# A change to a kernel

A Trainium2 kernel in Tile for eight cores. Each change is traced through the code before it is run; then its result is given, and at the end why.

## The inputs

From the reference program:

~~~python
D_MODEL = 1024
BATCH = 1
SEQ = 256
DEPTH = 2
HEAD_DIM = 64
D_MIX = D_MODEL
DN_HEADS = 6
DN_WIDTH = DN_HEADS * HEAD_DIM
FX_HEADS = 6
FX_WIDTH = FX_HEADS * HEAD_DIM
POOL_GROUPS = 4
POOL_WIDTH = D_MIX - DN_WIDTH - FX_WIDTH
POOL_GROUP_DIM = POOL_WIDTH // POOL_GROUPS
POOL_WINDOWS = (2, 4, 8, 16)
CONV_WIDTH = 4
DN_CHUNK = 64
FX_BLOCK = 128
D_FF = 2816
N_EXPERTS = 8
TOP_K = 2
D_FF_EXPERT = 1536
N_DENSE = (DEPTH + 1) // 2
N_MOE = DEPTH // 2
EPS = 1e-6
N_IN = 4 * DN_WIDTH + 2 * DN_HEADS + 3 * FX_WIDTH + FX_HEADS + POOL_WIDTH
kernel_name = 'hybrid_deltanet_fox_pool_moe'
F32 = jnp.float32
_drawn_inputs = setup_float32
def setup_float32(seed: int = 0) -> dict:
    key = jax.random.key(0)
    ks = list(jax.random.split(key, 32))
    counter = [0]
    def nk():
        counter[0] += 1
        return ks[counter[0] - 1]
    def nrm(shape, scale):
        return scale * jax.random.normal(nk(), shape, F32)
    def gain(shape):
        return 1.0 + nrm(shape, 0.05)
    L = DEPTH
    x = nrm((BATCH, SEQ, D_MODEL), 1.0)
    norm1 = gain((L, D_MODEL))
    w_in = nrm((L, D_MODEL, N_IN), D_MODEL ** -0.5)
    dn_conv = nrm((L, CONV_WIDTH, 3 * DN_WIDTH), CONV_WIDTH ** -0.5)
    dn_a_log = jnp.log(jax.random.uniform(nk(), (L, DN_HEADS), F32, 1.0, 16.0))
    dt0 = jnp.exp(jax.random.uniform(nk(), (L, DN_HEADS), F32, math.log(1e-3), math.log(1e-1)))
    dn_dt_bias = dt0 + jnp.log(-jnp.expm1(-dt0))
    dn_onorm = gain((L, HEAD_DIM))
    fx_qnorm = gain((L, HEAD_DIM))
    fx_knorm = gain((L, HEAD_DIM))
    fx_f_bias = 2.0 + nrm((L, FX_HEADS), 0.5)
    pool_w = nrm((L, POOL_GROUPS, POOL_GROUP_DIM, POOL_GROUP_DIM), POOL_GROUP_DIM ** -0.5)
    pool_scale = 1.0 + nrm((L, POOL_WIDTH), 0.1)
    w_out = nrm((L, D_MIX, D_MODEL), 0.5 * D_MIX ** -0.5)
    norm2 = gain((L, D_MODEL))
    ffn_gate = nrm((N_DENSE, D_MODEL, D_FF), D_MODEL ** -0.5)
    ffn_up = nrm((N_DENSE, D_MODEL, D_FF), D_MODEL ** -0.5)
    ffn_down = nrm((N_DENSE, D_FF, D_MODEL), 0.5 * D_FF ** -0.5)
    router = nrm((N_MOE, D_MODEL, N_EXPERTS), D_MODEL ** -0.5)
    moe_gate = nrm((N_MOE, N_EXPERTS, D_MODEL, D_FF_EXPERT), D_MODEL ** -0.5)
    moe_up = nrm((N_MOE, N_EXPERTS, D_MODEL, D_FF_EXPERT), D_MODEL ** -0.5)
    moe_down = nrm((N_MOE, N_EXPERTS, D_FF_EXPERT, D_MODEL), 0.5 * D_FF_EXPERT ** -0.5)
    return {'x': x, 'norm1': norm1, 'w_in': w_in, 'dn_conv': dn_conv, 'dn_a_log': dn_a_log,
            'dn_dt_bias': dn_dt_bias, 'dn_onorm': dn_onorm, 'fx_qnorm': fx_qnorm, 'fx_knorm': fx_knorm,
            'fx_f_bias': fx_f_bias, 'pool_w': pool_w, 'pool_scale': pool_scale, 'w_out': w_out,
            'norm2': norm2, 'ffn_gate': ffn_gate, 'ffn_up': ffn_up, 'ffn_down': ffn_down,
            'router': router, 'moe_gate': moe_gate, 'moe_up': moe_up, 'moe_down': moe_down}
def setup_float32(seed=0):
    import zlib
    import numpy as np
    out = dict(_drawn_inputs(seed))
    spreads = {}
    factors = {'fx_qnorm': 3.781, 'fx_knorm': 3.669}
    for name, (base, spread) in spreads.items():
        noise = np.random.default_rng([zlib.crc32(name.encode()), seed]).standard_normal(out[name].shape)
        drawn = base * np.exp(spread * noise) if base else spread * noise
        out[name] = __import__('jax').numpy.asarray(drawn.astype(out[name].dtype))
    for name, factor in factors.items():
        out[name] = (out[name] * factor).astype(out[name].dtype)
    return out
def setup_inputs():
    return {k: jnp.asarray(v).astype(jnp.bfloat16) for k, v in setup_float32(0).items()}
~~~

## The kernel

This version passes the check below. Parts that the changes do not touch are left out, as marked.

~~~python
import contextlib
import concourse.bass as bass
from concourse import mybir
F32 = mybir.dt.float32
BF = mybir.dt.bfloat16
I32 = mybir.dt.int32
AF = mybir.ActivationFunctionType
OP = mybir.AluOpType
AX = mybir.AxisListType
ET = mybir.EngineType
GROUPS = [list(range(8))]
AX8 = ("core_a", "core_b", "hbm")
EPS = 1e-6
NEG = -1.0e30
CLAMP = 40.0
LNEXP = "natural_log_exp_and_others"
def input_shard_spec():
    return {
        "w_out": (None, None, AX8),
        "ffn_gate": (None, None, AX8),
        "ffn_up": (None, None, AX8),
        "ffn_down": (None, AX8, None),
        "router": (None, AX8, None),
        "moe_gate": (None, AX8, None, None),
        "moe_up": (None, AX8, None, None),
        "moe_down": (None, AX8, None, None),
    }
def kernel(tc, ins, outs):
    nc = tc.nc
    with (
        tc.sbuf_pool(name="const", bufs=1) as cp,
        tc.sbuf_pool(name="work", bufs=1) as wp,
        tc.psum_pool(name="psum", bufs=2) as pp,
        nc.allow_low_precision("bf16 operands with fp32 accumulation"),
    ):
        with tc.manual_schedule(engines={ET.PE, ET.Activation, ET.DVE, ET.Pool}):
            _body(tc, nc, ins, outs[0], cp, wp, pp)
def _body(tc, nc, ins, out, cp, wp, pp):
    V, A, G, PE, SP = nc.vector, nc.scalar, nc.gpsimd, nc.tensor, nc.sync
    mm = PE.matmul
    def ct(shape, dt, name):
        return cp.tile(shape, dt, name=name)
    def wt(shape, dt, name, bufs=1):
        return wp.tile(shape, dt, name=name, tag=name, bufs=bufs)
    def ps(tag, shape, dt=F32):
        return pp.tile(shape, dt, name="ps_" + tag, tag=tag, bufs=1 if tag in ("c0", "c1") else 2)
    def rng(v, lo, hi):
        return nc.s_assert_within(v, lo, hi, skip_runtime_bounds_check_because="function of the core index in range(8)")
    def off(eng):
        pid = eng.partition_id()
        is6 = rng(eng.snap((pid * 43) >> 8), 0, 1)
        is7 = rng(eng.snap((pid + 1) >> 3), 0, 1)
        h = rng(eng.snap(pid - is6 - is7), 0, 5)
        return pid, is6, is7, h
    def spin(n, rhs=None, tag="pj"):
        w = 512 if rhs is None else 256
        p = ps(tag, [128, 512])
        for i in range(n):
            mm(p[:, 0:w], lhsT=warm[:, 0:128], rhs=warm[:] if rhs is None else rhs,
               start=True, stop=True)
# ... lines 61 to 66 left out
    xtok = cp.tile([128, 2, 1024], BF, name="xtok", tag="ag", bufs=3)
# ... lines 68 to 71 left out
    for l in range(2):
        W3.append(cp.tile([128, 8, 3, 128], BF, name=f"W3_{l}", tag=f"W3_{l}"))
# ... lines 74 to 76 left out
    def load_wab(l, e):
        e.dma_start(out=wab[:, l, :, 0:12], in_=wv[l][:, :, 1536:1548])
        e.dma_start(out=wab[:, l, :, 12:18], in_=wv[l][:, :, 2700:2706])
# ... lines 80 to 83 left out
    def load_pb3():
      for j, nm in enumerate(("dn_dt_bias", "dn_a_log", "fx_f_bias")):
        SP.dma_start(out=pb3[64:70, j, :], in_=ins[nm].rearrange("l h -> (l h)").unsqueeze(0).to_broadcast([6, 12]))
    pid, is6, is7, h = off(SP)
    def load_w3(l, b):
        if b == 0:
            o1 = h * 64 + is6 * (2706 - 320) + is7 * 128
            o2 = h * 64 + 1548 + is6 * (2770 - 1868) + is7 * 128
        else:
            o1 = h * 64 + 384 * b
            o2 = h * 64 + 1548 + 384 * b
        SP.dma_start(out=W3[l][:, :, b, 0:64], in_=wv[l][:, :, bass.ds(rng(SP.snap(o1), 0, 2898), 64)])
        SP.dma_start(out=W3[l][:, :, b, 64:128], in_=wv[l][:, :, bass.ds(rng(SP.snap(o2), 0, 2898), 64)])
    def load_w4(l):
        SP.dma_start(out=W4[l][:, :, 0:64], in_=wv[l][:, :, bass.ds(h * 64 + 1152, 64)])
# ... lines 99 to 104 left out
    G.memset(stag[:], 0.0)
    G.memset(stag[0:4, 0:64], 1.0)
    SP.dma_start(out=stag[0:2, 64:128], in_=ins["fx_qnorm"][:, :])
    SP.dma_start(out=stag[2:4, 64:128], in_=ins["fx_knorm"][:, :])
    SP.dma_start(out=stag[4:6, 0:64], in_=ins["dn_onorm"][:, :])
    SP.dma_start(out=stag[6:8, :], in_=ins["pool_scale"][:, bass.ds(is7 * 128, 128)])
    SP.dma_start(out=stag[8:10, :], in_=ins["norm1"][:, bass.ds(pid * 128, 128)])
    SP.dma_start(out=stag[10:12, :], in_=ins["norm2"][:, bass.ds(pid * 128, 128)])
    pw0 = ct([128, 2, 64], BF, "pw0")
    SP.dma_start(out=pw0[:], in_=ins["pool_w"][:, bass.ds(is7 * 2, 2)].rearrange("l g c d -> (g c) l d"))
    Wrb = ct([128, 8], BF, "Wrb")
    SP.dma_start(out=Wrb[:], in_=ins["router"][0])
    Wo = ct([128, 2, 8, 128], BF, "Wo")
    def load_wo(l):
        wo = ins["w_out"][l]
        SP.dma_start(out=Wo[0:64, l, 0:6, :], in_=wo[0:384, :].rearrange("(k p) c -> p k c", p=64))
        SP.dma_start(out=Wo[64:128, l, 0:6, :], in_=wo[384:768, :].rearrange("(k p) c -> p k c", p=64))
        SP.dma_start(out=Wo[:, l, 6:8, :], in_=wo[768:1024, :].rearrange("(k p) c -> p k c", p=128))
    load_wo(0)
    Wg = ct([128, 8, 352], BF, "Wg")
    Wu = ct([128, 8, 352], BF, "Wu")
    Wd = ct([128, 3, 1024], BF, "Wd")
    SP.dma_start(out=Wg[:], in_=ins["ffn_gate"][0].rearrange("(k p) c -> p k c", p=128))
    SP.dma_start(out=Wu[:], in_=ins["ffn_up"][0].rearrange("(k p) c -> p k c", p=128))
    SP.dma_start(out=Wd[:, 0:2, :], in_=ins["ffn_down"][0, 0:256, :].rearrange("(k p) c -> p k c", p=128))
    SP.dma_start(out=Wd[0:96, 2, :], in_=ins["ffn_down"][0, 256:352, :])
    load_wab(1, SP)
    load_w4(1)
    for b in (1, 0, 2):
        load_w3(1, b)
    load_wo(1)
    Mg = ct([128, 8, 1536], BF, "Mg")
    Mu = ct([128, 8, 1536], BF, "Mu")
    Md = ct([128, 12, 1024], BF, "Md")
    mg = ins["moe_gate"][0, 0].rearrange("(k p) c -> p k c", p=128)
    mu = ins["moe_up"][0, 0].rearrange("(k p) c -> p k c", p=128)
    md = ins["moe_down"][0, 0].rearrange("(k p) c -> p k c", p=128)
    def load_moe(k):
        SP.dma_start(out=Mg[:, k:k + 2, :], in_=mg[:, k:k + 2, :])
        SP.dma_start(out=Mu[:, k:k + 2, :], in_=mu[:, k:k + 2, :])
    SP.dma_start(out=Mg[:, 0:2, :], in_=mg[:, 0:2, :])
    def load_moe_mid():
        V.memset(Mg[0:1, 2:6:2, 0:1], 0.0)
        V.memset(Mu[0:1, 2:6:2, 0:1], 0.0)
        load_moe(2)
        load_moe(4)
    def load_moe_rest():
        V.memset(Mg[0:1, 6, 0:1], 0.0)
        V.memset(Mu[0:1, 0:8:6, 0:1], 0.0)
        V.memset(Md[0:1, 0:12:4, 0:1], 0.0)
        SP.dma_start(out=Mu[:, 0:2, :], in_=mu[:, 0:2, :])
        load_moe(6)
        for k in range(0, 12, 4):
            SP.dma_start(out=Md[:, k:k + 4, :], in_=md[:, k:k + 4, :])
    spin(5)
    io_i = ct([128, 128], F32, "io_i")
    G.iota(io_i[:], pattern=[[1, 128]], base=0, channel_multiplier=0, allow_small_or_imprecise_dtypes=True)
    io_p = ct([128, 1], I32, "io_p")
    G.iota(io_p[:], pattern=[[0, 1]], base=0, channel_multiplier=1)
    epst = ct([128, 1], F32, "epst")
    G.memset(epst[:], EPS)
    R = slice(64, 70)
    clampt = ct([128, 1], F32, "clampt")
    G.memset(clampt[:], CLAMP)
    e6 = ct([70, 6], F32, "e6")
    G.memset(e6[R, :], 1.0)
    G.affine_select(out=e6[R, :], in_=e6[R, :], pattern=[[-1, 6]], compare_op=OP.is_equal,
                    fill=0.0, base=0, channel_multiplier=1)
    keep = ct([70, 256], BF, "keep")
    G.memset(keep[R, :], 1.0)
    TLF = ct([128, 128], F32, "TLF")
    xrow = ct([128, 3, 256], F32, "xrow")
    bcol = ct([128, 1], F32, "bcol")
    G.memset(bcol[:], 0.0)
    for t in (TLF,):
        G.memset(t[:], 0.0)
        G.memset(t[R, :], 1.0)
    onesr = ct([128, 128], F32, "onesr")
    G.memset(onesr[:], 1.0 / (16 * 1024))
    onesh = ct([128, 128], BF, "onesh")
    G.memset(onesh[:], 1.0 / (16 * 1024))
    tab = ct([128, 4, 8], F32, "tab")
    G.memset(tab[:], 0.0)
    G.memset(tab[:, 0, 0:6], 1.0)
    G.memset(tab[64:128, 1, :], 1.0)
    G.memset(tab[:, 1, 7:8], 1.0)
    G.memset(tab[:, 2, 7:8], 1.0)
    G.memset(tab[64:128, 3, 7:8], 1.0)
    bd = ct([128, 128], BF, "bd")
    G.memset(bd[:], 0.0)
    G.memset(bd[0:64, 0:64], 1.0)
    G.memset(bd[64:128, 64:128], 1.0 / 64)
    bd2 = ct([64, 64], BF, "bd2")
    G.memset(bd2[:], 1.0 / 64)
    G.memset(xrow[:], 0.0)
    ones16 = ct([128, 16], BF, "ones16")
    G.memset(ones16[:], 1.0)
    io_pf = ct([128, 1], F32, "io_pf")
    V.tensor_copy(io_pf[:], io_p[:])
    ident = ct([128, 128], BF, "ident")
    V.tensor_scalar(ident[:], io_i[:], io_pf[:], None, OP.is_equal)
    identf = ct([128, 128], F32, "identf")
    V.tensor_scalar(identf[:], io_i[:], io_pf[:], None, OP.is_equal)
    jb = ct([128, 8], I32, "jb")
    jf = ct([128, 8], F32, "jf")
    for i, sh in enumerate((1, 4)):
        V.tensor_scalar(jb[:, i:i + 1], io_p[:], sh, None, OP.arith_shift_right)
    V.tensor_copy(jf[:, 0:2], jb[:, 0:2])
    def rsqrt(o, i, scale=1.0, post=-0.5):
        A.activation(o, i, AF.Ln, bias=epst[0:o.shape[0], :], scale=scale)
        A.activation(o, o, AF.Exp, scale=post)
    xT0 = cp.tile([128, 8, 256], BF, name="xT0", tag="ag", bufs=3)
    lmask = ct([128, 3, 128], BF, "lmask")
    for i, b in enumerate((2, 16)):
        vi = wt([128, 128], F32, "vi", 2)
        G.iota(vi[:], pattern=[[1, 128 // b], [0, b]], base=0, channel_multiplier=0,
               allow_small_or_imprecise_dtypes=True)
        G.tensor_scalar(lmask[:, 2 - 2 * i, :], vi[:], jf[:, i:i + 1], None, OP.is_equal)
    gT = ct([128, 8], F32, "gT")
    pg0 = ps("pj", [128, 8], BF)
    PE.transpose(pg0[:], stg0[:], ident[0:8, 0:8])
    V.tensor_copy(gT[:], pg0[:])
    junk = cp.tile([128, 8, 128], BF, name="junk", tag="agh", bufs=4)
    ss0 = ct([128, 2], F32, "ss0")
    for b in range(2):
        A.activation(junk[:].rearrange("p a b -> p (a b)"), xtok[:, b, :], AF.Square, accum_out=ss0[:, b:b + 1])
    rsqrt(ss0[:], ss0[:], 1.0 / 1024)
    stgA = ct([24, 64], BF, "stgA")
    for q, tag in enumerate(("c0", "c1", "fx", "pj")):
        if q == 2:
            V.tensor_copy(stgA[:], stga[:, bass.ds(hv * 64, 64)])
        px = ps(tag, [128, 2, 256], BF)
        for b in range(2):
            for k in range(2):
                PE.transpose(px[:, k, 128 * b:128 * b + 128],
                             xtok[:, b, (2 * q + k) * 128:(2 * q + k + 1) * 128], ident[:])
        for k in range(2):
            kk = 2 * q + k
            if kk not in (5, 7):
                V.tensor_scalar(xT0[:, kk, :], px[:, k, :], gT[:, kk:kk + 1], None, OP.mult)
            else:
                A.activation(xT0[:, kk, :], px[:, k, :], AF.Copy, scale=gT[:, kk:kk + 1])
    def w4_cols(l):
        for j, (c0, s0) in enumerate(((hv, 0), (hv + 6, 1), (hv + 12, 2))):
            V.tensor_copy(W4[l][:, :, 64 + s0:70:3], wab[:, l, :, bass.ds(c0, 1)].to_broadcast([128, 8, 2]))
    cdiag = ct([64, 24, 64], BF, "cdiag")
    sA_ = ct([64, 24], F32, "sA_")
    def conv_cols():
        p = ps("sx", [64, 24], BF)
        PE.transpose(p[:], stgA[:], ident[0:24, 0:24])
        return p
    def conv_diags(l):
        for b in (1, 0, 2):
            conv_diag(l, b)
    def conv_diag(l, b):
        r = b * 8 + l * 4
        t = l * 12 + b
        G.tensor_tensor(cdiag[:, r:r + 4, :], ident[0:64, 0:64].unsqueeze(1).to_broadcast([64, 4, 64]),
                        sA_[:, t:t + 10:3].unsqueeze(2).to_broadcast([64, 4, 64]), OP.mult)
    pcc = conv_cols()
    spin(2)
    dg = wt([128, 2, 128], F32, "dg")
    for b in range(2):
        V.tensor_scalar(dg[:, b, :], identf[:], ss0[:, b:b + 1], 16.0 * 1024, OP.mult, OP.mult)
    V.tensor_copy(sA_[:], pcc[:])
    conv_diag(0, 1)
    w4_cols(0)
    def ecol(i):
        return e6[R, i:i + 1]
    rc_ = ct([70, 16], F32, "rc_")
    def rcol(i):
        return rc_[R, i:i + 1]
    V.tensor_tensor(rcol(0), ecol(0), ecol(3), OP.add)
    V.tensor_tensor(rcol(1), ecol(1), ecol(4), OP.add)
    V.tensor_scalar(rcol(2), rcol(0), 2.0, -1.0, OP.mult, OP.add)
    V.tensor_scalar(rcol(3), rcol(1), -1.0, 1.0, OP.mult, OP.add)
    V.scalar_tensor_tensor(rcol(10), ecol(2), -1.0, ecol(5), OP.mult, OP.subtract)
    V.tensor_scalar(rcol(8), ecol(0), -1.0, None, OP.mult)
    V.tensor_copy(rcol(9), ecol(3))
    V.tensor_tensor(rcol(15), ecol(3), ecol(4), OP.add)
    V.tensor_copy(bcol[R, :], ecol(4))
    fb = ct([70, 1], F32, "fb")
    V.tensor_tensor(fb[R, :], ecol(5), ecol(4), OP.subtract)
    mP = ct([128, 128], BF, "mP")
    mF = ct([128, 128], BF, "mF")
    sel = ct([128, 4], F32, "sel")
    hsel = sel[:, 0:1]
    psel = ct([128, 1], F32, "psel")
    nhsel = ct([128, 1], F32, "nhsel")
    def scan_consts():
        V.tensor_scalar(mP[:], io_i[:], io_pf[:], NEG, OP.is_lt, OP.mult)
        V.tensor_scalar(keep[R, :], keep[R, :], rcol(3), None, OP.mult)
    def sel_consts():
        V.tensor_copy(sel[:], tab[:, :, bass.ds(pidv, 1)].rearrange("p a o -> p (a o)"))
    def attn_consts():
        V.tensor_scalar(psel[:], hsel, -1.0, 1.0, OP.mult, OP.add)
        V.tensor_scalar(nhsel[:], hsel, -0.5, None, OP.mult)
        V.tensor_scalar(mF[:], io_i[:], io_pf[:], NEG, OP.is_gt, OP.mult)
    def more_consts():
        V.tensor_scalar(TLF[R, :], TLF[R, :], ecol(5), None, OP.mult)
    pr0 = ps("fx", [128, 256])
    for b in range(2):
        mm(pr0[:, 128 * b:128 * b + 128], lhsT=onesr[:], rhs=dg[:, b, :], start=True, stop=True)
    r0 = wt([128, 256], F32, "r")
    A.copy(r0[:], pr0[:])
    def first_r():
        return r0
    win = ct([128, 1], F32, "win")
    ic16 = ct([128, 16], F32, "ic16")
    icnt = ct([128, 256], F32, "icnt")
    pt6 = ct([70, 6], F32, "pt6")
    ea = ct([70, 2], F32, "ea")
    def head_params():
        V.tensor_copy(pt6[R, :], pb3[R, :, :].rearrange("p j (l h) -> p (j l) h", l=2)[:, :, bass.ds(hv, 1)].rearrange("p a o -> p (a o)"))
        V.tensor_scalar(rc_[R, 4:6], pt6[R, 0:2], rcol(0), None, OP.mult)
        V.scalar_tensor_tensor(rc_[R, 4:6], pt6[R, 4:6], rcol(10), rc_[R, 4:6], OP.mult, OP.add)
        A.activation(ea[R, :], pt6[R, 2:4], AF.Exp)
    def window():
        V.tensor_scalar(win[:], sel[:, 1:2], 2.0, 2.0, OP.mult, OP.add)
        V.scalar_tensor_tensor(win[:], sel[:, 2:3], 4.0, win[:], OP.mult, OP.add)
        V.scalar_tensor_tensor(win[:], sel[:, 3:4], 8.0, win[:], OP.mult, OP.add)
    def counts():
        V.tensor_scalar(ic16[:], io_i[:, 0:16], 1.0, win[:], OP.add, OP.min)
        V.reciprocal(ic16[:], ic16[:])
    def rscales(l):
        G.tensor_scalar(rcol(11 + l), ea[R, l:l + 1], ecol(0), -1.0, OP.mult, OP.mult)
        G.tensor_scalar(rcol(6 + l), ea[R, l:l + 1], ecol(3), -1.0, OP.mult, OP.mult)
        G.tensor_tensor(rcol(6 + l), rcol(6 + l), fb[R, :], OP.add)
    def masks():
        G.tensor_tensor(lmask[:, 1, :], lmask[:, 0, :], lmask[:, 2, :], OP.subtract)
        same16 = wt([128, 128], BF, "same16")
        G.tensor_copy(same16[:], lmask[:, 0, :])
        G.tensor_tensor(lmask[:, 0, :], ident[:], lmask[:, 2, :], OP.subtract)
        G.tensor_scalar(lmask[:, 2, :], same16[:], -1.0, 1.0, OP.mult, OP.add)
    sT = ct([128, 12], F32, "sT")
    pls_ = ct([128, 2], F32, "pls_")
    onq = ct([64, 2], F32, "onq")
    res0 = ct([128, 256], F32, "res0")
    pw = ct([128, 2, 128], BF, "pw")
    def pool_consts():
        G.tensor_copy(icnt[:], ic16[:, 15:16].to_broadcast([128, 256]))
        G.tensor_copy(icnt[:, 0:16], ic16[:])
    def late_params():
        p = ps("sx", [128, 12], BF)
        PE.transpose(p[:], stag[0:12, :], ident[0:12, 0:12])
        A.copy(sT[:], p[:])
        G.tensor_scalar(sT[:, 0:2], sT[:, 0:2], 0.125, None, OP.mult)
        G.tensor_scalar(onq[:], sT[0:64, 4:6], hsel[0:64, :], None, OP.mult)
        G.tensor_scalar(pls_[:], sT[:, 6:8], psel[:], None, OP.mult)
    def residual():
        pidp = PE.partition_id()
        pr = ps("c0", [128, 256])
        for b in range(2):
            mm(pr[:, b * 128:(b + 1) * 128], lhsT=xtok[:, b, bass.ds(pidp * 128, 128)], rhs=ident[:],
               start=True, stop=True)
        A.copy(res0[:], pr[:])
    io1 = ct([128, 128], F32, "io1")
    tri = ct([128, 128], BF, "tri")
    onesb = ct([128, 128], BF, "onesb")
    Wr = ct([128, 8], F32, "Wr")
    def moe_consts():
        G.tensor_scalar(io1[:], io_i[:], 1.0, None, OP.add)
        G.tensor_scalar(tri[:], io_i[:], io_pf[:], None, OP.is_ge)
        G.memset(onesb[:], 1.0)
        G.tensor_copy(Wr[:], Wrb[:])
    def exchange(sends, name):
        with multi([d for d, *_ in sends]) as send:
            for d, src, kind, pat in sends:
                send(d, src, kind, pat)
    @contextlib.contextmanager
    def multi(dsts):
        with tc.collective(replica_groups=GROUPS, shared_outs=[d[:] for d in dsts], sems=len(dsts)) as cc:
            sems, pend = list(cc.sems), []
            def send(d, src, kind, pat):
                sem = sems.pop(0)
                inc = cc.remote_dma_broadcast_einops(d[:], src, remote_sem=sem, **{kind: pat})
                pend.append((sem, inc, d))
            def wait():
                for sem, inc, d in pend:
                    cc.wait_inc(sem, inc, acquire=[d[:]])
                pend.clear()
            send.wait = wait
            yield send
            wait()
    def agtile(name):
        return cp.tile([128, 8, 256], BF, name=name, tag="ag", bufs=3)
    def allgather(src, name):
        dst = agtile(name)
        exchange([(dst, src, "repeat", "R p f -> S p R f")], name)
        return dst
    def share_x(res, gcol, name):
        xs = wt([128, 256], BF, "xs")
        V.tensor_scalar(xs[:], res[:], gcol, None, OP.mult)
        sq = wt([128, 256], BF, "sqs")
        A.activation(sq[:], res[:], AF.Square)
        p = ps("fx", [16, 256])
        mm(p[:], lhsT=ones16[:], rhs=sq[:], start=True, stop=True)
        ssr = wt([16, 256], BF, "ssr")
        V.tensor_copy(ssr[:], p[:])
        spin(3)
        spin(8, xs[:])
        dst = agtile(name)
        ssa = wt([128, 256], BF, "ssa")
        exchange([(dst, xs[:], "repeat", "R p f -> S p R f"),
                  (ssa, ssr[:], "repeat", "R p f -> S (R p) f")], name)
        return dst, ssa
    def row_rms(ssa):
        p = ps("fx", [128, 256])
        mm(p[:], lhsT=onesh[:], rhs=ssa[:], start=True, stop=True)
        r = wt([128, 256], F32, "r")
        rsqrt(r[:], p[:])
        return r
    D = slice(0, 64)
    H = slice(64, 128)
    JB = ((0, 256, 0), (256, 128, 128))
    def mixer(l, xT, rfun):
        pad = wt([128, 3, 260], BF, "pad")
        G.memset(pad[:, :, 0:4], 0.0)
        t4 = wt([70, 256], F32, "t4")
        rx = wt([70, 256], F32, "rx")
        ra = wt([70, 256], F32, "ra")
        sz = wt([64, 256], F32, "sz")
        gz = wt([64, 256], F32, "gz")
        qk = wt([128, 2, 256], BF, "qk")
        vT = wt([128, 256], BF, "vT")
        val = wt([70, 256], F32, "val")
        XR, XL, XLb = (xrow[:, i, :] for i in range(3))
        pj = {}
        def proj(b, tag):
            pj[b] = ps(tag, [128, 256])
            for k in range(8):
                mm(pj[b][:], lhsT=W3[l][:, k, b, :], rhs=xT[:, k, :], start=(k == 0), stop=(k == 7))
        def scaled(b):
            V.tensor_tensor(pad[:, b, 4:260], pj[b][:], r[:], OP.mult)
        pc = {}
        sk = wt([64, 256], F32, "sk")
        sv = wt([64, 256], F32, "sv")
        sq = wt([64, 256], F32, "sq")
        def conv(b, tag):
            pc[b] = ps(tag, [64, 256])
            for tau in range(4):
                mm(pc[b][:], lhsT=cdiag[:, b * 8 + l * 4 + tau, :], rhs=pad[D, b, 1 + tau:257 + tau],
                   start=(tau == 0), stop=(tau == 3))
        def sig(t, i, src=None):
            A.activation(t, t if src is None else src, AF.Ln if i == 1 else AF.Exp, **(
                dict(bias=1.0) if i == 1 else dict(scale=-1.0)))
        def clamped(t, b):
            V.tensor_scalar(t, pc[b][:], -CLAMP, None, OP.max)
        pj[1] = ps("pj", [128, 256])
        for k in range(8):
            if l and k == 4:
                r = rfun()
            mm(pj[1][:], lhsT=W3[l][:, k, 1, :], rhs=xT[:, k, :], start=(k == 0), stop=(k == 7))
        if l == 0:
            r = rfun()
        if l == 0:
            head_params()
        scaled(1)
        G.tensor_copy(qk[H, 1, :], pad[H, 1, 4:260])
        if l == 0:
            conv_diag(0, 0)
            rscales(0)
            conv_diag(0, 2)
            scan_consts()
        p4 = ps("pj", [70, 256])
        for k in range(8):
            mm(p4[:], lhsT=W4[l][:, k, :], rhs=xT[:, k, :], start=(k == 0), stop=(k == 7))
        V.tensor_tensor(t4[:], p4[:], r[0:70, :], OP.mult)
        ra_ops = [(lambda: A.activation(ra[R, :], t4[R, :], AF.Abs, scale=rcol(2), bias=rcol(4 + l))),
                  (lambda: A.activation(ra[R, :], ra[R, :], AF.Exp, scale=-1.0)),
                  (lambda: A.activation(ra[R, :], ra[R, :], AF.Ln, bias=1.0))]
        conv(1, "fx")
        if l == 0:
            sel_consts()
        clamped(sk[:], 1)
        V.tensor_scalar(rx[R, :], t4[R, :], rcol(2), rcol(4 + l), OP.mult, OP.add)
        for i, f in enumerate(ra_ops):
            f()
            sig(sk[:], i)
        if l:
            load_moe_rest()
        proj(0, "c0")
        if l == 0:
            masks()
            attn_consts()
        scaled(0)
        proj(2, "c1")
        conv(0, "sx")
        if l == 0:
            late_params()
        sqk = wt([128, 2, 256], BF, "sqk")
        rn = wt([128, 2, 256], F32, "rn")
        qn = wt([128, 2, 256], BF, "qn")
        A.activation(sq[:], pc[0][:], AF.Relu, bias=clampt[D, :])
        spin(2, tag="c0")
        V.scalar_tensor_tensor(rx[R, :], rx[R, :], 0.0, ra[R, :], OP.max, OP.add)
        V.tensor_tensor(qk[D, 1, :], sk[:], pc[1][:], OP.mult)
        V.tensor_tensor(sqk[:, 1, :], qk[:, 1, :], qk[:, 1, :], OP.mult)
        pn1 = ps("pj", [128, 256])
        mm(pn1[:], lhsT=bd[:], rhs=sqk[:, 1, :], start=True, stop=True)
        rsqrt(rn[:, 1, :], pn1[:])
        V.tensor_tensor_scan(val[R, :], keep[R, :], rx[R, :], 0.0, OP.mult, OP.add)
        G.tensor_copy(qk[H, 0, :], pad[H, 0, 4:260])
        G.tensor_scalar(sz[:], t4[D, :], -CLAMP, None, OP.max)
        V.tensor_scalar(XR[R, :], val[R, :], rcol(6 + l), rcol(8), OP.mult, OP.add)
        V.tensor_scalar(XLb[R, :], val[R, :], rcol(11 + l), rcol(15), OP.mult, OP.add)
        V.scalar_tensor_tensor(qn[:, 1, :], qk[:, 1, :], sT[:, 2 + l:3 + l], rn[:, 1, :], OP.mult, OP.mult)
        scaled(2)
        V.tensor_scalar(XL[R, :], val[R, :], rcol(11 + l), rcol(9), OP.mult, OP.add)
        if l == 0:
            more_consts()
            window()
            counts()
        Z = 16
        xp = wt([128, Z + 256], F32, "xp")
        G.memset(xp[:, 0:Z], 0.0)
        G.tensor_copy(xp[:, Z:], pad[:, 0, 4:260])
        sA = wt([128, Z + 256], F32, "sA")
        tA = wt([128, Z + 256], F32, "tA")
        G.memset(sA[:, 0:1], 0.0)
        G.tensor_tensor(sA[:, 1:], xp[:, 1:], xp[:, 0:Z + 255], OP.add)
        for w, c in ((2, 1), (4, 2), (8, 3)):
            G.tensor_tensor(tA[:, w:], sA[:, 0:Z + 256 - w], sel[:, c:c + 1].to_broadcast([128, Z + 256 - w]), OP.mult)
            G.tensor_tensor(sA[:, w:], sA[:, w:], tA[:, w:], OP.add)
            if w == 2:
                G.tensor_copy(vT[H], pad[H, 2, 4:260])
        if l == 0:
            pool_consts()
            rscales(1)
        G.tensor_tensor(sA[:, Z:], sA[:, Z:], icnt[:], OP.mult)
        yp = wt([128, 256], BF, "yp")
        G.tensor_tensor(yp[:], sA[:, Z:], xp[:, Z:], OP.subtract)
        def expo_mat(x_, lhs, js=(0, 1)):
            for j in js:
                c0, n, i0 = JB[j]
                mm(x_[:, c0:c0 + n], lhsT=lhs[:, 128 * j:128 * j + 128], rhs=XR[:, i0:i0 + n], start=True, stop=False)
                mm(x_[:, c0:c0 + 128], lhsT=ident[:], rhs=mP[:], start=False, stop=True)
        EA = wt([128, 512], BF, "EA")
        EP = wt([128, 384], BF, "EP")
        XA = ps("c0", [128, 512])
        for _ in range(4):
            mm(XA[:], lhsT=warm[:, 0:128], rhs=warm[:], start=True, stop=True)
        expo_mat(XA, XLb)
        conv(2, "fx")
        A.activation(EA[:, 0:384], XA[:, 0:384], AF.Exp)
        XP = ps("fx", [128, 512])
        KK = ps("pj", [128, 512])
        for j, (c0, n, i0) in enumerate(JB):
            mm(KK[:, c0:c0 + n], lhsT=qn[D, 1, 128 * j:128 * j + 128], rhs=qn[D, 1, i0:i0 + n], start=True, stop=True)
        A.activation(sq[:], sq[:], AF.Exp, scale=-1.0, bias=clampt[D, :])
        sig(sq[:], 1)
        A.activation(sv[:], pc[2][:], AF.Relu, bias=clampt[D, :])
        sig(sz[:], 0)
        sig(sq[:], 2)
        A.activation(sv[:], sv[:], AF.Exp, scale=-1.0, bias=clampt[D, :])
        def diag(t):
            return t.rearrange("p (a b) -> p a b", a=2)[:, :, 0:128]
        def lm(i):
            return lmask[:, i, :].unsqueeze(1).to_broadcast([128, 2, 128])
        Sl = wt([128, 3, 2, 128], BF, "Sl")
        EA0 = wt([128, 2, 128], BF, "EA0")
        V.tensor_tensor(EA0[:], diag(EA[:]), lm(0), OP.mult)
        V.tensor_tensor(Sl[:, 0], diag(KK[:]), EA0[:], OP.mult)
        S = wt([128, 2, 256], BF, "S")
        Sf = S[:].rearrange("p a b -> p (a b)")
        V.scalar_tensor_tensor(Sf[:, 0:384], KK[:, 0:384], -1.0, EA[:, 0:384], OP.mult, OP.mult)
        def masked(i):
            V.tensor_tensor(Sl[:, i], S[:, :, 0:128], lm(i), OP.mult)
        if l == 0:
            G.memset(pw[:], 0.0)
            for j in range(2):
                G.tensor_copy(pw[64 * j:64 * j + 64, :, 64 * j:64 * j + 64], pw0[64 * j:64 * j + 64])
        PT = wt([128, 2, 256], BF, "PT")
        Vf = wt([128, 2, 64], BF, "Vf")
        Rv = wt([128, 2, 64], BF, "Rv")
        beta = wt([128, 2], F32, "beta")
        pe = wt([128, 2, 256], BF, "pe")
        nmx = wt([128, 2], F32, "nmx")
        rs = wt([128, 2], F32, "rs")
        rd = wt([128, 2, 128], BF, "rd")
        FT = wt([128, 3, 128], BF, "FT")
        plm = wt([128, 256], F32, "plm")
        snd = wt([128, 256], BF, "snd")
        L10 = wt([128, 128], BF, "L10")
        sc = [None, None]
        st = {}
        def scores(qb, early):
            n = 128 * (qb + 1)
            if early:
                sc[qb] = ps("sx", [128, 256])
                mm(sc[qb][:, 0:n], lhsT=TLF[:], rhs=XR[:, 0:n], start=True, stop=False)
                mm(sc[qb][:, n - 128:n], lhsT=ident[:], rhs=mF[:], start=False, stop=False)
            else:
                mm(sc[qb][:, 0:n], lhsT=qn[H, 0, 128 * qb:128 * qb + 128], rhs=qn[H, 1, 0:n], start=False, stop=True)
        def rowmax(qb):
            n = 128 * (qb + 1)
            V.tensor_reduce(nmx[:, qb:qb + 1], sc[qb][:, 0:n], AX.X, OP.max, negate=True)
        def expo(qb):
            n = 128 * (qb + 1)
            A.activation(pe[:, qb, 0:n], sc[qb][:, 0:n], AF.Exp, bias=nmx[:, qb:qb + 1], accum_out=rs[:, qb:qb + 1])
        def norm(qb):
            V.reciprocal(rs[:, qb:qb + 1], rs[:, qb:qb + 1])
            V.tensor_scalar(rd[:, qb, :], ident[:], rs[:, qb:qb + 1], None, OP.mult)
        def after_0():
            V.tensor_tensor(qk[D, 0, :], sq[:], pc[0][:], OP.mult)
            V.tensor_tensor(sqk[:, 0, :], qk[:, 0, :], qk[:, 0, :], OP.mult)
            sig(sv[:], 1)
            sig(sz[:], 1)
            sig(sz[:], 2)
            G.tensor_tensor(gz[:], sz[:], t4[D, :], OP.mult)
            expo_mat(XP, XL, (0,))
            pb = ps("pj", [128, 2])
            for j in range(2):
                mm(pb[:, j:j + 1], lhsT=XR[:, 128 * j:128 * j + 128], rhs=bcol[:], start=True, stop=True)
            st["pb"] = pb
        def after_a1():
            pn0 = ps("pj", [128, 256])
            mm(pn0[:], lhsT=bd[:], rhs=sqk[:, 0, :], start=True, stop=True)
            sig(sv[:], 2)
            A.activation(beta[:], st["pb"][:], AF.Exp)
            A.activation(rn[:, 0, :], pn0[:], AF.Ln, bias=epst[:])
            masked(2)
        def after_b1():
            V.tensor_tensor(vT[D], sv[:], pc[2][:], OP.mult)
            expo_mat(XP, XL, (1,))
            A.activation(rn[:, 0, :], rn[:, 0, :], AF.Exp, scale=-0.5)
            p = ps("pj", [128, 128], BF)
            PE.transpose(p[:], S[:, 0, 128:256], ident[:])
            V.tensor_copy(L10[:], p[:])
        def after_c1():
            V.scalar_tensor_tensor(qn[:, 0, :], qk[:, 0, :], sT[:, l:l + 1], rn[:, 0, :], OP.mult, OP.mult)
            A.activation(EP[:], XP[:, 0:384], AF.Exp)
            ptv = ps("pj", [128, 2, 128], BF)
            for j in range(2):
                PE.transpose(ptv[:, j, :], vT[:, 128 * j:128 * j + 128], ident[:])
            st["ptv"] = ptv
            scores(0, True)
        def after_d1():
            scores(1, False)
            for j in range(2):
                V.tensor_scalar(Rv[:, j, :], st["ptv"][:, j, 0:64], beta[:, j:j + 1], None, OP.mult)
            A.copy(Vf[:], st["ptv"][:, :, 64:128])
        def after_a2():
            scores(0, False)
            QK = ps("pj", [128, 512])
            for j, (c0, n, i0) in enumerate(JB):
                mm(QK[:, c0:c0 + n], lhsT=qn[D, 1, 128 * j:128 * j + 128], rhs=qn[D, 0, i0:i0 + n],
                   start=True, stop=True)
            rowmax(1)
            V.tensor_tensor(PT[:, 1, 0:128], QK[:, 256:384], EP[:, 256:384], OP.mult)
            st["QK"] = QK
        def after_b2():
            expo(1)
            rowmax(0)
            V.tensor_tensor(PT[:, 0, :], st["QK"][:, 0:256], EP[:, 0:256], OP.mult)
            st["py"] = ps("pj", [128, 256])
            mm(st["py"][:], lhsT=pw[:, l, :], rhs=yp[:], start=True, stop=True)
        def after_c2():
            expo(0)
            norm(1)
        def after_d2():
            A.activation(plm[:], st["py"][:], AF.Copy, scale=pls_[:, l:l + 1])
        def stage(n, build, name, bufs=1):
            out_ = []
            for d in range(2):
                p = ps(f"c{d}", [128, n, 128])
                build(p, d)
                t = wt([128, n, 128], BF, f"{name}{d}", bufs)
                (V.tensor_copy if d == 0 else A.copy)(t[:], p[:])
                out_.append(t)
            for _ in range(2):
                mm(XP[:, 384:512], lhsT=warm[:, 0:128], rhs=warm[:, 0:128], start=True, stop=True)
            return out_
        def acc(o, *terms):
            for i, (a_, b_) in enumerate(terms):
                mm(o, lhsT=a_, rhs=b_, start=(i == 0), stop=(i == len(terms) - 1))
        I_ = ident[:]
        masked(1)
        scores(1, True)
        def b0(p, d):
            acc(p[:, 1, :], (I_, I_), (Sl[:, 0, d, :], I_))
            acc(p[:, 0, :], (I_, I_), (I_, Sl[:, 0, d, :]))
        T = stage(2, b0, "xy", 2)
        after_0()
        for g, hooks in ((1, (after_a1, after_b1, after_c1, after_d1)), (2, (after_a2, after_b2, after_c2, after_d2))):
            def ba(p, d):
                acc(p[:, 0, :], (Sl[:, g, d, :], T[d][:, 1, :]))
                acc(p[:, 1, :], (T[d][:, 1, :], Sl[:, g, d, :]))
            E1 = stage(2, ba, "e")
            hooks[0]()
            def bb(p, d):
                e, et = E1[d][:, 0, :], E1[d][:, 1, :]
                acc(p[:, 0, :], (et, e))
                acc(p[:, 1, :], (e, et))
                acc(p[:, 2, :], (I_, T[d][:, 0, :]), (e, T[d][:, 0, :]))
            E2 = stage(3, bb, "f")
            hooks[1]()
            def bc(p, d):
                e, et, ft = (E2[d][:, i, :] for i in range(3))
                acc(p[:, 0, :], (et, e))
                acc(p[:, 1, :], (I_, ft), (e, ft))
            E4 = stage(2, bc, "g")
            hooks[2]()
            def bd_(p, d):
                e, gt = E4[d][:, 0, :], E4[d][:, 1, :]
                acc(p[:, 0, :], (I_, gt), (e, gt))
                if g == 1:
                    acc(p[:, 1, :], (gt, I_), (gt, e))
            T = stage(2 if g == 1 else 1, bd_, "xy" if g == 1 else "xz", 2 if g == 1 else 1)
            hooks[3]()
        def fox0():
            ppt = ps("fx", [128, 3, 128])
            for i, (qb, k0) in enumerate(((0, 0), (1, 0), (1, 128))):
                mm(ppt[:, i, :], lhsT=pe[:, qb, k0:k0 + 128], rhs=rd[:, qb, :], start=True, stop=True)
            V.tensor_copy(FT[:], ppt[:])
        def fox():
            pf = ps("fx", [128, 256])
            mm(pf[H, :], lhsT=Vf[:, 0, :], rhs=FT[:, 0:2, :].rearrange("p a b -> p (a b)"), start=True, stop=False)
            mm(pf[H, 128:256], lhsT=Vf[:, 1, :], rhs=FT[:, 2, :], start=False, stop=True)
            st["pf"] = pf
        U = wt([128, 2, 64], BF, "U")
# ... lines 726 to 731 left out
        WT = wt([128, 128], BF, "WT")
# ... lines 733 to 756 left out
        for b in range(2):
            V.scalar_tensor_tensor(og[:, th[b]], pos_[b][:], onq[:, l:l + 1], gz[:, th[b]], OP.mult, OP.mult)
            V.tensor_tensor(og[:, th[b]], og[:, th[b]], plm[D, th[b]], OP.add)
        V.scalar_tensor_tensor(snd[H], st["pf"][H], hsel[H], plm[H], OP.mult, OP.add)
        for b in range(2):
            V.tensor_tensor(snd[D, th[b]], og[:, th[b]], rno[:, th[b]], OP.mult)
# ... lines 763 to 765 left out
    def wout(l, o, res, name):
        p = ps("c0", [128, 256])
        for k in range(8):
            mm(p[:], lhsT=Wo[:, l, k, :], rhs=o[:, k, :], start=(k == 0), stop=(k == 7))
        nres = ct([128, 256], F32, name)
        V.tensor_tensor(nres[:], p[:], res[:], OP.add)
        return nres
    snd = mixer(0, xT0, first_r)
# ... lines 774 to 782 left out
    for j, n in enumerate((128, 128, 96)):
        pg = ps("pj", [128, 256])
        pu = ps("sx", [128, 256])
        for k in range(8):
            mm(pg[0:n], lhsT=Wg[:, k, c0:c0 + n], rhs=xT[:, k, :], start=(k == 0), stop=(k == 7))
# ... lines 788 to 804 left out
    parts = [cp.tile([128, 8, 128], BF, name=f"part{t}", tag="agh", bufs=4) for t in range(2)]
    rcs = [cp.tile([128, 8, 128], BF, name=f"rc0{t}", tag="agh", bufs=4) for t in range(2)]
    pds = {}
    pieces = {(0, 0): (0, 4, "c1"), (0, 1): (4, 2, "fx"), (0, 2): (6, 2, "c0"),
              (1, 0): (0, 4, "pj"), (1, 1): (4, 2, "sx"), (1, 2): (6, 2, "fx")}
    def down(t, i, js):
        c0, n_, tag = pieces[t, i]
        if js[0] == 0:
            pds[t, i] = ps(tag, [128, n_, 128])
        for j in js:
            n = (128, 128, 96)[j]
            for c in range(n_):
                mm(pds[t, i][:, c, :], lhsT=Wd[0:n, j, 128 * (c0 + c):128 * (c0 + c) + 128],
                   rhs=hid[0:n, j, 128 * t:128 * t + 128], start=(j == 0 and c == 0), stop=(j == 2 and c == n_ - 1))
    def emit(t, i):
        c0, n_, _ = pieces[t, i]
        (V.tensor_copy if i == 1 else A.copy)(parts[t][:, c0:c0 + n_, :], pds[t, i][:])
# ... lines 822 to 835 left out
    for t in range(2):
        p = ps(("c0", "c1")[t], [128, 128])
        for k in range(8):
            mm(p[:], lhsT=ident[:], rhs=rcs[t][:, k, :], start=(k == 0), stop=(k == 7))
        V.tensor_tensor(res2[:, 128 * t:128 * t + 128], p[:], res1[:, 128 * t:128 * t + 128], OP.add)
    xT, ssa = share_x(res2, sT[:, 9:10], "xg2")
    snd = mixer(1, xT, lambda: row_rms(ssa))
    o = allgather(snd[:], "o1")
    res3 = wout(1, o, res2, "res3")
    CAP = 96
# ... lines 846 to 860 left out
    x6 = cp.tile([128, 8, 2, 128], BF, name="x6", tag="ag", bufs=3)
# ... lines 862 to 870 left out
    lgt = ct([128, 2, 9], F32, "lgt")
    V.tensor_reduce(lgt[:].rearrange("p a b -> p (a b)"), l6[:].rearrange("p r f -> p f r"), AX.X, OP.add)
    rcl = ct([128, 2], F32, "rcl")
    A.activation(rcl[:].unsqueeze(2), lgt[:, :, 8:9], AF.Ln, bias=epst[:], scale=16.0)
# ... lines 875 to 880 left out
    V.tensor_tensor(inb[:].unsqueeze(2), mine, m8[:, :, 1:2], OP.is_ge)
    pcs = ps("fx", [128, 2])
    mm(pcs[:, 0:1], lhsT=tri[:], rhs=inb[:, 0:1], start=True, stop=True)
    mm(pcs[:, 1:2], lhsT=tri[:], rhs=inb[:, 1:2], start=True, stop=False)
# ... lines 885 to 895 left out
    late = cp.tile([128, 8, 3, 128], BF, name="late", tag="W3_0")
# ... lines 897 to 899 left out
    def crowd():
        pc8 = ps("fx", [128, 8])
        for b in range(2):
            mm(pc8[:], lhsT=onesb[:], rhs=in8[:, b, :], start=(b == 0), stop=(b == 1))
        V.tensor_reduce(cntf[:], pc8[0:1, :], AX.X, OP.max)
        V.tensor_copy(cnt[:], cntf[:])
    def gates():
        V.tensor_tensor(d3[:, :, 0:1], mine, m8[:, :, 0:1], OP.subtract)
        V.tensor_tensor(d3[:, :, 1:2], m8[:, :, 1:2], m8[:, :, 0:1], OP.subtract)
        for b in range(2):
            A.activation(d3[:, b, :], d3[:, b, :], AF.Exp, scale=rcl[:, b:b + 1])
        V.tensor_scalar(den[:], d3[:, :, 1:2], 1.0, None, OP.add)
        V.reciprocal(den[:], den[:])
        V.tensor_tensor(gate[:].unsqueeze(2), d3[:, :, 0:1], den[:], OP.mult)
        V.tensor_tensor(gate[:], gate[:], inb[:], OP.mult)
    pga = cp.tile([CAP, 8, 2, 128], BF, name="pga", tag="ag", bufs=3)
    rcs = [cp.tile([CAP, 8, 64], BF, name=f"rc1{h}", tag="agh", bufs=4) for h in range(2)]
    fin = ct([128, 2, 128], BF, "fin")
    fo_t = cp.tile([128, 8, 3, 128], BF, name="fo_t", tag="W3_1")
    fo_f = fo_t[:].rearrange("p a b c -> p (a b c)")
    fos = [fo_f[:, 1024 * b:1024 * b + 1024].rearrange("p (k c) -> p k c", k=8) for b in range(2)]
    def expert(base, send):
        po_ = pos
        if base:
            po_ = wt([128, 2], F32, "posb")
            V.tensor_scalar(po_[:], pos[:], -float(base), None, OP.add)
        Pm = wt([128, 2, CAP], BF, "Pm")
        for b in range(2):
            V.tensor_scalar(Pm[:, b, :], io1[:, 0:CAP], po_[:, b:b + 1], mr[:, b:b + 1], OP.is_equal, OP.mult)
        xgs = wt([128, 8, CAP], BF, "xgs")
        for q in range(2):
            p = ps(("pj", "sx")[q], [128, 4, CAP])
            for k in range(4):
                for b in range(2):
# ... lines 934 to 946 left out
        for j in range(0, 12, 2):
            pg = ps("pj", [128, 2, CAP])
            pu = ps("sx", [128, 2, CAP])
            for w_, p in ((Mg, pg), (Mu, pu)):
                for i in range(2):
# ... lines 952 to 957 left out
            if j == 4:
                ppg = ps("fx", [CAP, 2, 128], BF)
                for b in range(2):
                    PE.transpose(ppg[:, b, :], Pg[:, b, :], ident[:])
# ... lines 962 to 968 left out
        yv = ym[0:CAP, :].rearrange("p (h s f) -> p h s f", h=2, s=8)
        for h, s0, n, tag in ((0, 0, 8, "c1"), (1, 0, 4, "fx"), (1, 4, 4, "c0")):
            p = ps(tag, [CAP, n, 64])
            for j in range(12):
# ... lines 973 to 978 left out
        send.wait()
        po = {(b, h): ps(("pj", "sx")[b], [128, 64]) for b in range(2) for h in range(2)}
        for b, h in po:
            if not base:
# ... lines 983 to 990 left out
    def store():
        for b in range(2):
            SP.dma_start(out=out[0, 128 * b:128 * b + 128, :], in_=fos[b][:].rearrange("p k c -> p (k c)"))
# ... lines 994 to 1000 left out
    with tc.If(over[0] > CAP):
        for base in (CAP, 2 * CAP):
            with multi([pga] + rcs) as send:
                po = expert(base, send)
                for b, h in po:
                    f = fin[:, b, 64 * h:64 * h + 64]
                    V.tensor_tensor(f, po[b, h][:], f, OP.add)
        with multi(fos) as send:
            for b in range(2):
# ... lines 1010 to 1012 left out
~~~

## The check

Each version is built for the chip and then run in the instruction-level simulator with its race detector on. The run must end, and the outputs must be finite and agree with the reference within bounds. A version can fail by a data race, a semaphore race, a deadlock, NaN or inf, wrong values, a read of memory that it has not written, or a refusal by the build. The simulator fills memory that was never written with NaN and refuses most reads of bytes that still belong to an earlier tile. Tile gives a tile its slot at its first write; tiles of one tag take their slots in the order in which the code first writes them, while other ready work may be reordered; a deadlock over slots is found when the kernel is built. The race detector takes semaphore waits and drains, with what follows from them, as order. Queue order serves between TensorE's matmuls and transposes, except in the row-tile case below; on another engine it does not order a compute instruction's write after an earlier compute instruction's read, whatever the distance. It also counts as data races, when nothing orders them, two engines on one PSUM bank and 32-partition quadrant, reads included; two matmuls from different row tiles of one tiling mode into one bank and quadrant; and two Pool instructions in which different Q7 cores both read or both write the same 16 partitions, the cores being counted from each operand's start partition. A wait on an engine's compute instruction covers its earlier compute instructions. Most reads of SBUF or PSUM bytes last written under another tensor's name are refused, padding included.

## Change 1, to the kernel above

~~~diff
--- before.py
+++ after.py
@@ -183,13 +183,17 @@
     G.memset(onesr[:], 1.0 / (16 * 1024))
     onesh = ct([128, 128], BF, "onesh")
     G.memset(onesh[:], 1.0 / (16 * 1024))
-    tab = ct([128, 4, 8], F32, "tab")
+    tab = ct([128, 5, 8], F32, "tab")
     G.memset(tab[:], 0.0)
     G.memset(tab[:, 0, 0:6], 1.0)
     G.memset(tab[64:128, 1, :], 1.0)
     G.memset(tab[:, 1, 7:8], 1.0)
     G.memset(tab[:, 2, 7:8], 1.0)
     G.memset(tab[64:128, 3, 7:8], 1.0)
+    G.memset(tab[0:64, 4, 0:7], 2.0)
+    G.memset(tab[64:128, 4, 0:7], 4.0)
+    G.memset(tab[0:64, 4, 7:8], 8.0)
+    G.memset(tab[64:128, 4, 7:8], 16.0)
     bd = ct([128, 128], BF, "bd")
     G.memset(bd[:], 0.0)
     G.memset(bd[0:64, 0:64], 1.0)
@@ -287,7 +291,7 @@
     V.tensor_tensor(fb[R, :], ecol(5), ecol(4), OP.subtract)
     mP = ct([128, 128], BF, "mP")
     mF = ct([128, 128], BF, "mF")
-    sel = ct([128, 4], F32, "sel")
+    sel = ct([128, 5], F32, "sel")
     hsel = sel[:, 0:1]
     psel = ct([128, 1], F32, "psel")
     nhsel = ct([128, 1], F32, "nhsel")
@@ -309,7 +313,7 @@
     A.copy(r0[:], pr0[:])
     def first_r():
         return r0
-    win = ct([128, 1], F32, "win")
+    win = sel[:, 4:5]
     ic16 = ct([128, 16], F32, "ic16")
     icnt = ct([128, 256], F32, "icnt")
     pt6 = ct([70, 6], F32, "pt6")
@@ -319,12 +323,8 @@
         V.tensor_scalar(rc_[R, 4:6], pt6[R, 0:2], rcol(0), None, OP.mult)
         V.scalar_tensor_tensor(rc_[R, 4:6], pt6[R, 4:6], rcol(10), rc_[R, 4:6], OP.mult, OP.add)
         A.activation(ea[R, :], pt6[R, 2:4], AF.Exp)
-    def window():
-        V.tensor_scalar(win[:], sel[:, 1:2], 2.0, 2.0, OP.mult, OP.add)
-        V.scalar_tensor_tensor(win[:], sel[:, 2:3], 4.0, win[:], OP.mult, OP.add)
-        V.scalar_tensor_tensor(win[:], sel[:, 3:4], 8.0, win[:], OP.mult, OP.add)
     def counts():
-        V.tensor_scalar(ic16[:], io_i[:, 0:16], 1.0, win[:], OP.add, OP.min)
+        V.tensor_scalar(ic16[:], io_i[:, 0:16], 1.0, win, OP.add, OP.min)
         V.reciprocal(ic16[:], ic16[:])
     def rscales(l):
         G.tensor_scalar(rcol(11 + l), ea[R, l:l + 1], ecol(0), -1.0, OP.mult, OP.mult)
@@ -488,6 +488,8 @@
             masks()
             attn_consts()
         scaled(0)
+        if l == 0:
+            more_consts()
         proj(2, "c1")
         conv(0, "sx")
         if l == 0:
@@ -511,10 +513,6 @@
         V.scalar_tensor_tensor(qn[:, 1, :], qk[:, 1, :], sT[:, 2 + l:3 + l], rn[:, 1, :], OP.mult, OP.mult)
         scaled(2)
         V.tensor_scalar(XL[R, :], val[R, :], rcol(11 + l), rcol(9), OP.mult, OP.add)
-        if l == 0:
-            more_consts()
-            window()
-            counts()
         Z = 16
         xp = wt([128, Z + 256], F32, "xp")
         G.memset(xp[:, 0:Z], 0.0)
@@ -528,12 +526,6 @@
             G.tensor_tensor(sA[:, w:], sA[:, w:], tA[:, w:], OP.add)
             if w == 2:
                 G.tensor_copy(vT[H], pad[H, 2, 4:260])
-        if l == 0:
-            pool_consts()
-            rscales(1)
-        G.tensor_tensor(sA[:, Z:], sA[:, Z:], icnt[:], OP.mult)
-        yp = wt([128, 256], BF, "yp")
-        G.tensor_tensor(yp[:], sA[:, Z:], xp[:, Z:], OP.subtract)
         def expo_mat(x_, lhs, js=(0, 1)):
             for j in js:
                 c0, n, i0 = JB[j]
@@ -542,15 +534,15 @@
         EA = wt([128, 512], BF, "EA")
         EP = wt([128, 384], BF, "EP")
         XA = ps("c0", [128, 512])
-        for _ in range(4):
+        for _ in range(3):
             mm(XA[:], lhsT=warm[:, 0:128], rhs=warm[:], start=True, stop=True)
         expo_mat(XA, XLb)
-        conv(2, "fx")
         A.activation(EA[:, 0:384], XA[:, 0:384], AF.Exp)
-        XP = ps("fx", [128, 512])
         KK = ps("pj", [128, 512])
         for j, (c0, n, i0) in enumerate(JB):
             mm(KK[:, c0:c0 + n], lhsT=qn[D, 1, 128 * j:128 * j + 128], rhs=qn[D, 1, i0:i0 + n], start=True, stop=True)
+        conv(2, "fx")
+        XP = ps("fx", [128, 512])
         A.activation(sq[:], sq[:], AF.Exp, scale=-1.0, bias=clampt[D, :])
         sig(sq[:], 1)
         A.activation(sv[:], pc[2][:], AF.Relu, bias=clampt[D, :])
@@ -568,6 +560,14 @@
         S = wt([128, 2, 256], BF, "S")
         Sf = S[:].rearrange("p a b -> p (a b)")
         V.scalar_tensor_tensor(Sf[:, 0:384], KK[:, 0:384], -1.0, EA[:, 0:384], OP.mult, OP.mult)
+        if l == 0:
+            counts()
+        if l == 0:
+            pool_consts()
+            rscales(1)
+        G.tensor_tensor(sA[:, Z:], sA[:, Z:], icnt[:], OP.mult)
+        yp = wt([128, 256], BF, "yp")
+        G.tensor_tensor(yp[:], sA[:, Z:], xp[:, Z:], OP.subtract)
         def masked(i):
             V.tensor_tensor(Sl[:, i], S[:, :, 0:128], lm(i), OP.mult)
         if l == 0:
~~~

### Trace

1. Hunks in order.
 a. `tab` grows from [128,4,8] to [128,5,8] F32; four Pool memsets fill plane 4.
 b. `sel` grows from [128,4] to [128,5].
 c. `win` becomes the view `sel[:, 4:5]` instead of its own tile.
 d. `window()` goes; `counts()` takes `win` as its second scalar.
 e. `more_consts()` (VectorE, `TLF`) moves up to just after `scaled(0)`.
 f. The old call site of `more_consts`, `window` and `counts` goes.
 g. The calls `pool_consts()` and `rscales(1)`, the `icnt` product and `yp` (all Pool) leave the place after the window loop.
 h. Warm matmuls into `XA` (tag c0) go from 4 to 3; `conv(2, "fx")` and the `XP` tile move behind the `KK` matmuls (tag pj).
 i. `counts()` and the Pool block from g reappear after the write of `Sf`.

2. Hunk a, values. The old formula was 2 + 2*sel1 + 4*sel2 + 8*sel3. Plane 1 is 1 on partitions 64-127 for every core, and on all partitions for core 7. Plane 2 is 1 for core 7, and plane 3 is 1 on the upper half for core 7.
 Cores 0 to 6: lower half 2, upper half 2+2 = 4.
 Core 7: lower half 2+2+4 = 8, upper half 2+2+4+8 = 16.
 The new plane holds 2 and 4 in columns 0:7 and 8 and 16 in column 7. The numbers are identical for core 0, a middle core 3, and cores 6 and 7.

3. Hunk a, coverage. Is every byte of plane 4 written before `sel_consts` reads it? `G.memset(tab[:], 0.0)` writes all five planes, and the four new memsets split the plane into halves 0:64 and 64:128 and columns 0:7 and 7:8, which is the whole of it. The read is `tab[:, :, bass.ds(pidv, 1)]`, five elements per partition at stride 8, with the largest index 4*8+7 = 39 of 40. In bounds.

4. Hunk a, Pool cores. The memset of `tab[64:128, 4, 0:7]` starts at partition 64, so its cores are counted from there, while `tab[:]` counts from 0; different cores write partitions 64-79. The Trainium skill (GPSIMD Engine Reference) says consecutive Pool instructions are no barrier between cores, and that a completion wait is needed.
 For the overlapping bytes, this is a write after a write on one tile, and dependencies of that kind are tracked and given semaphores within the managed context. `manual_schedule` fixes the order of instructions; nothing printed turns off the generated waits.
 Against the neighbours `tab[:, 2, 7:8]` and `tab[64:128, 3, 7:8]` the bytes are disjoint: planes 2 and 3 against plane 4. No byte can end with the wrong value, since each memset writes a constant to its own addresses. Between the new lower and upper memsets the partitions are disjoint, and the two upper ones share start partition 64, hence the same cores.
 What stays open is only whether the detector keys on partitions without bytes. The pair `tab[:, 2, 7:8]` and `tab[64:128, 3, 7:8]` has exactly that shape, and the version before is stated to pass, so a detector of that kind would have fired on it unless something ordered that pair. A small remainder of doubt is kept here.

5. Hunk b and c, order. `sel_consts()` writes all five columns on VectorE after `conv(1, "fx")`, and `counts()` reads `sel[:, 4:5]` on VectorE much later. Queue order alone is no shield for a read after a write, as the VectorE page warns, but the read is of the same tile `sel`, so the dependency is seen and a semaphore is placed. The name of the bytes is still `sel`, so no other tensor's bytes are read.

6. Hunk d, operand. `V.tensor_scalar(ic16[:], io_i[:, 0:16], 1.0, win, OP.add, OP.min)`: immediate 1.0, then a [128,1] F32 pointer scalar, all starting at partition 0 in SBUF. Legal. With `io_i` 0..15 the result is min(t+1, window); for window 2 it is 1, 2, 2, ..., and column 15 equals the window even for 16. `win` without `[:]` is already an access pattern, like `hsel`. No printed line uses `win` or `window` elsewhere.

7. Space. `tab` goes from 128 to 160 bytes per partition and `sel` from 16 to 20, while the 4-byte `win` tile disappears. Net growth is about 32 bytes at most; no total is formed.

8. Hunk e. `more_consts` multiplies `TLF[R, :]` by `ecol(5)` in place. Writers before: `G.memset(t[:], 0.0)`, `G.memset(t[R, :], 1.0)`; `e6` comes from Pool `affine_select`. All precede in the text. Reader: `scores(qb, True)` with `lhsT=TLF[:]`, first called as `scores(1, True)` after `masked(1)`. The move only lengthens the gap between write and read. In layer 1 it is not called. Nothing between the two places reads or writes `TLF`.

9. Hunk h, warm matmuls. Each is `start=True, stop=True` into `XA`, and `expo_mat` then starts columns 0:256 afresh, adds `mP` into 0:128, starts 256:384, adds there. The second start clears bits for the whole bank but not data (PSUM page), and no later accumulation goes to 0:256. `EA` reads 0:384, all written. One warm matmul fewer changes no value.

10. Hunk h, slots. Tag fx has two slots. First-write order in layer 0 around here: `pr0`, `pc[1]`, `pc[2]`, `XP`, then `ppt`, `pf`. Before the change it was the same, because `conv(2)` still precedes the first write of `XP`, which is a matmul in `stage` after `b0`.
 `pc[2]` takes `pr0`'s slot, freed by `A.copy(r0[:], pr0[:])`; in layer 1 `row_rms` has that place, freed by its `rsqrt`. `XP` takes `pc[1]`'s slot, last read in `V.tensor_tensor(qk[D, 1, :], sk[:], pc[1][:], ...)`, long before.
 Tag pj goes `p4`, `pn1`, `KK`, `pb` as before. No cycle over slots arises.

11. Hunk h, cross-engine order. PE now does `XA`, `KK`, `conv(2)`.
 - `KK` needs `qn[D, 1]`, a VectorE result needing `rn[:, 1]` from ScalarE, which needs `pn1`, already issued.
 - `conv(2)` needs `pad[D, 2]` from `scaled(2)`, which VectorE issues after `qn` and which needs `proj(2)`, issued earlier.
 - ScalarE's `EA` Exp needs only `XA`; its later `sv` Relu on `pc[2]` stands after the moved `conv(2)`.
 No engine waits on something queued behind its own waiter.

12. Hunk h, row tiles and banks. `KK` contracts partitions 0-63 and `conv(2)` too (`cdiag` [64,...], `pad[D, ...]`), into different tiles and so different banks. ScalarE reads `XA` in c0 while PE writes pj and fx: separate banks.

13. Hunk g and i, Pool order. Between the old and new position no printed line issues a Pool instruction: `expo_mat`, `conv`, `KK` are PE, the activations ScalarE, `EA0`, `Sl`, `Sf` VectorE. Pool's own sequence, loop, `pool_consts`, `rscales(1)`, `sA` product, `yp`, `pw`, is therefore unchanged.

14. Could Pool now block something VectorE needs before `counts()`? Pool's `pool_consts` waits for `ic16`; VectorE reaches `counts` after `Sf`, which needs `KK` and `EA`. `EA0` reads `lmask`, written by `masks()` far earlier on Pool. `vT[H]` is copied inside the loop, before the wait. `gz` and `pw` come later on Pool, after `counts` on VectorE. The chain has no loop back.

15. Readers of moved results. `yp` is read in `after_b2` by the `py` matmul, `icnt` by the moved product just after `pool_consts`, in layer 1 again from layer 0's value. `rcol(7)` and `rcol(12)` from `rscales(1)` are read outside it only in layer 1. All writes still come first.

16. Removed waits. `window()` read only `sel`, and wrote `win`, whose only reader was `counts`; nothing else hung on it.

17. Weighing. Values match, slot orders hold, and no wait cycle was found. The riskiest new accesses are the half-partition memsets of `tab` plane 4; against the full memset `G.memset(tab[:], 0.0)` they are closed by its being a tracked predecessor. The forecast is a pass, with a small chance of a Pool-core race report.

Verdict before the run: it passes the check (chance of passing: 92 in 100).

### Result

The version passed the check.

## Why change 1 passed

A near version deadlocked:

~~~text
concourse.bass_interp.DeadlockException: Deadlock detected!
Tile ps_sx_527 (needed by I-528, InstMatmult from kernel.py::595) is waiting for a slot of tag 'sx' of pool 'psum' (bufs=2); all of that tag's slots are held by ps_sx_422, ps_sx_492.
If the tiles on a line above must be live at the same time, raise bufs= for their tag or give some of them another tag.
Core 0, ins I-529, InstMatmult from kernel.py::596 deadlocked waiting for instruction I-528, InstMatmult from kernel.py::595 to start in instruction I-529
Core 0, ins I-531, InstMatmult from kernel.py::680 deadlocked waiting for instruction I-529, InstMatmult from kernel.py::596 to start in instruction I-531
[cut]
~~~

From that version to this one:

~~~diff
--- before.py
+++ after.py
@@ -527,10 +527,4 @@
             if w == 2:
                 G.tensor_copy(vT[H], pad[H, 2, 4:260])
-        if l == 0:
-            pool_consts()
-            rscales(1)
-        G.tensor_tensor(sA[:, Z:], sA[:, Z:], icnt[:], OP.mult)
-        yp = wt([128, 256], BF, "yp")
-        G.tensor_tensor(yp[:], sA[:, Z:], xp[:, Z:], OP.subtract)
         def expo_mat(x_, lhs, js=(0, 1)):
             for j in js:
@@ -545,9 +539,9 @@
         expo_mat(XA, XLb)
         A.activation(EA[:, 0:384], XA[:, 0:384], AF.Exp)
-        XP = ps("fx", [128, 512])
         KK = ps("pj", [128, 512])
         for j, (c0, n, i0) in enumerate(JB):
             mm(KK[:, c0:c0 + n], lhsT=qn[D, 1, 128 * j:128 * j + 128], rhs=qn[D, 1, i0:i0 + n], start=True, stop=True)
-        conv(2, "sx")
+        conv(2, "fx")
+        XP = ps("fx", [128, 512])
         A.activation(sq[:], sq[:], AF.Exp, scale=-1.0, bias=clampt[D, :])
         sig(sq[:], 1)
@@ -569,4 +563,10 @@
         if l == 0:
             counts()
+        if l == 0:
+            pool_consts()
+            rscales(1)
+        G.tensor_tensor(sA[:, Z:], sA[:, Z:], icnt[:], OP.mult)
+        yp = wt([128, 256], BF, "yp")
+        G.tensor_tensor(yp[:], sA[:, Z:], xp[:, Z:], OP.subtract)
         def masked(i):
             V.tensor_tensor(Sl[:, i], S[:, :, 0:128], lm(i), OP.mult)
~~~

The fragile place is the slots of PSUM tag `sx`, which has `bufs` 2. `conv(2, "fx")` keeps `pc[2]` out of that tag.

In the passing version the first layer writes `sx` as `pc[0]`, the `late_params` tile, then `sc[1]` and `sc[0]`. `A.copy(sT[:], p[:])` frees the second slot, so `scores(1, True)` starts. `sc[0]` gets the slot of `pc[0]` after `after_0` has read it.

The near version had `conv(2, "sx")`. Then `ps_sx_422` and `ps_sx_492`, likely `pc[0]` and `pc[2]`, held both slots when `scores(1, True)` needed `ps_sx_527`. `pc[0]` is last read in `after_0` and `pc[2]` in `after_b1`. Both follow stage `b0` in the code: the VectorE copy in that stage waits for its matmuls, which stand behind `scores` on TensorE. The message shows the TensorE part of this: I-531, likely in `acc`, waits for I-529, which waits for I-528.

In `fx`, `pc[2]` reuses the slot of `pr0` or of the `row_rms` tile. `XP` takes that of `pc[1]`, already read for `qk[D, 1, :]`. The near version also ran `pool_consts()` ahead of `counts()`, so it read `ic16` before its write; the repair moves that block too, but the message does not report that fault. The rule, in code and message: a tile cannot start while every slot of its tag awaits a read queued behind it.

On a chip. No chip run of this version is shown, and a pass in the simulator leaves that open.

The trace in hindsight. The forecast was right. Step 10 decided it: it followed `pc[2]`, `XP` and their freed slots in `fx`. Its "No cycle over slots arises" was tested only for `fx` and `pj`; `sx`, where the near version failed, was not counted, though this diff leaves its order alone.

Step 16 is false: "`window()` read only `sel`" and "whose only reader was `counts`". Two of its three operations also read `win[:]`; the removal stays harmless.

Step 17 ranked the `tab` memsets as riskiest; the near run points to the slots. Step 4 rested on a guess about how the detector keys Pool cores; the pass settles that no such report arises here. No printed number recounted differs.

To carry over. When a convolution's output moves to another place or PSUM tag, list that tag's tiles in first-write order and check that, wherever every slot of the tag is held, one freeing read can run before the next tile's first matmul on the in-order TensorE queue.
